# A change to a kernel

A Trainium2 kernel in raw Bass. Each change is traced through the code before it is run; then its result is given, and at the end why.

## The inputs

From the reference program:

~~~python
D_MODEL = 1024
BATCH = 1
SEQ = 512
DEPTH = 1
CTX_LEN = 256
GRID_W = 64
HEAD_DIM = 128
N_Q_HEADS = D_MODEL // HEAD_DIM
N_KV_HEADS = N_Q_HEADS // 4
GQA_GROUP = N_Q_HEADS // N_KV_HEADS
ROPE_AXIS_DIM = HEAD_DIM // 2
ROPE_THETA = 10000.0
Q_BLOCK = 128
CONV_DIM = D_MODEL
CONV_WIDTH = 31
PEER_HEADS = 8
PEER_N_KEYS = 128
PEER_EXPERTS = PEER_N_KEYS * PEER_N_KEYS
PEER_TOPK = 16
PEER_KEY_DIM = 256
PEER_HALF = PEER_KEY_DIM // 2
PEER_CHUNK = 128
N_MOD = 6
EPS = 1e-6
Q_W = N_Q_HEADS * HEAD_DIM
KV_W = N_KV_HEADS * HEAD_DIM
IN_SPLITS = (Q_W, Q_W + KV_W, Q_W + 2 * KV_W, Q_W + 2 * KV_W + 2 * CONV_DIM, Q_W + 2 * KV_W + 2 * CONV_DIM + D_MODEL)
IN_W = IN_SPLITS[-1] + D_MODEL
N_MIXERS = 4
HEAD_DIM_2 = 64
N_Q_HEADS_2 = D_MODEL // HEAD_DIM_2
N_KV_HEADS_2 = 4
GQA_GROUP_2 = N_Q_HEADS_2 // N_KV_HEADS_2
ATTN_Q_DIM = N_Q_HEADS_2 * HEAD_DIM_2
ATTN_KV_DIM = N_KV_HEADS_2 * HEAD_DIM_2
ATTN_IN_DIM = ATTN_Q_DIM + 2 * ATTN_KV_DIM
SWA_WINDOW = 128
def setup_inputs(seed=0):
    out = dict(first_inputs(seed))
    for name, value in second_inputs(seed + 1).items():
        if name != "x":
            out[name + "_2"] = value
    return out
def setup_inputs(seed=0):
    import zlib
    import numpy as np
    out = dict(_drawn_inputs(seed))
    spreads = {}
    factors = {'ctx': 4.949,
     'b_mod': 3.969,
     'norm1_g': 2.966,
     'q_norm_g': 8.0,
     'k_norm_g': 8.0,
     'conv_b': 8.0,
     'conv_ln_g': 3.062,
     'conv_ln_b': 8.0,
     'norm_mix_2': 5.83,
     'norm_ffn_2': 4.054,
     'swa_sinks_2': 30.808}
    for name, (base, spread) in spreads.items():
        noise = np.random.default_rng([zlib.crc32(name.encode()), seed]).standard_normal(out[name].shape)
        drawn = base * np.exp(spread * noise) if base else spread * noise
        out[name] = __import__('jax').numpy.asarray(drawn.astype(out[name].dtype))
    for name, factor in factors.items():
        out[name] = (out[name] * factor).astype(out[name].dtype)
    return out
~~~

## The kernel

This version passes the check below. Parts that the changes do not touch are left out, as marked.

~~~python
from contextlib import ExitStack
import concourse.bass as bass
from concourse import mybir
F32 = mybir.dt.float32
F32R = mybir.dt.float32r
BF16 = mybir.dt.bfloat16
U32 = mybir.dt.uint32
ACT = mybir.ActivationFunctionType
ALU = mybir.AluOpType
AX = mybir.AxisListType
P = 128
D = 1024
KT = D // P
T = 512
TT = T // P
CTX = 256
S1 = T + CTX
ST = S1 // P
NH, NKV = 8, 2
TAPS = 31
PAD = TAPS // 2
GW = T + 2 * PAD
HP = 16
PH = HP // 2
TOPK = 16
NK = 128
# ... lines 27 to 29 left out
EPS = 1e-6
MOD_N = 6 * KT
RAW_SLOTS = 4
MOD1 = 2 * KT
MOD2A = 3 * KT
MOD_RING = RAW_SLOTS
U = MOD1
KV = U + 2 * KT
Q = KV + 4
AO = Q + NH
GC = AO + 2 * KT
CO = GC + KT
WO = CO + KT
# ... lines 43 to 51 left out
RAW = RAW_SLOTS
# ... lines 53 to 57 left out
DT = TT - 1
# ... lines 59 to 61 left out
SMALL = {}
_at = 0
for _name, _n in (("b_mod", MOD_N), ("norm1", KT), ("norm2", KT), ("final1", KT), ("conv_w", KT * TAPS),
                  ("conv_b", KT), ("ln_g", KT), ("ln_b", KT), ("q_g", 1), ("k_g", 1), ("mix", KT), ("ffn", KT),
                  ("final2", KT), ("c", 2 * KT), ("sinks", NH2), ("slopes", NH2), ("ident", P), ("ones", P),
# ... lines 67 to 70 left out
ARENA = 20736
A_G = 0
A_CONV = A_G + KT * GW
A_K = A_CONV + KT * T
A_V = A_K + NKV * S1
A_Q = A_V + ST * 2 * P
A_TMP = A_Q + NH * T
# ... lines 78 to 83 stand in the diff
A_ROT = A_QN + 2 * T
A_VF = A_ROT + 2 * T
A_P = A_X
# ... lines 87 to 89 left out
A_FOLD = A_MOD2 + RAW_SLOTS * D
A_GATE = A_G
A_XEND = A_X + 4608
assert A_XEND <= ARENA
# ... lines 94 to 118 left out
def build(nc, panels, mod2_d, small, xT_d, ctxT_d, rope_d, keys_d, dist_d, w_d, ge_d, out):
    with ExitStack() as ctx:
# ... lines 121 to 125 left out
        raw = sb("raw", [P, RAW, D])
        whi = sb("whi", [P, SPLIT, D], F32R)
        wlo = sb("wlo", [P, SPLIT, D], F32R)
        a_hi = sb("a_hi", [P, KT, T], F32R)
        a_lo = sb("a_lo", [P, KT, T], F32R)
# ... lines 131 to 133 left out
        mod = sb("mod", [P, MOD_N, 2])
        gs1 = sb("gs1", [P, KT])
        gs1c = sb("gs1c", [P, KT])
        gs2 = sb("gs2", [P, KT])
        c_act = sb("c_act", [P, KT, 2])
        token = sb("token", [P, TT + 1])
        tiny = sb("tiny", [P, 64])
        sq = sb("sq", [P, 2, T])
        rstd = sb("rstd", [P, T])
        nt = sb("nt", [P, 2, T])
        ar = sb("ar", [P, ARENA])
        ps = ctx.enter_context(nc.psum_tensor("ps", [P, 8, T], F32))
        def area(at, *dims):
            n = 1
            for d in dims:
                n *= d
            v = ar[:, at:at + n]
            if len(dims) == 2:
                v = v.rearrange("p (a b) -> p a b", a=dims[0])
            elif len(dims) == 3:
                v = v.rearrange("p (a b c) -> p a b c", a=dims[0], b=dims[1])
            return v
        def col(name, i=0, n=1):
            at = SMALL[name][0] + i
            return sm[:, at:at + n]
        ident, ones, perm = col("ident", 0, P), col("ones", 0, P), col("perm", 0, P)
        f32 = lambda ap: ap.bitcast(F32)
        def sems(names):
            return [sem(n) for n in names.split()]
        landed = [sem(f"landed{i}") for i in range(RAW)]
        hi_ready = sem("hi_ready")
        lo_ready = sem("lo_ready")
        used = sem("used")
        bank_done = sem("bank_done")
        bank_free = sem("bank_free")
        small_in, x_in, ctx_in, rope_in, keys_in, dist_in, out_written = sems(
# ... lines 170 to 182 stand in the diff
        sc_ready, top_ready, mx_ready, p_ready, rs_ready, pn_ready, pt_ready, pt_done, pv_ready, ohi_ready, o_ready = sems(
            "sc_ready top_ready mx_ready p_ready rs_ready pn_ready pt_ready pt_done pv_ready ohi_ready o_ready")
        cv_sum, cv_mu, cv_xc, cv_sq, cv_used, cv_rt, cv_rstd, cv_t, cv_act, cv_hi, cv_ready = sems(
            "cv_sum cv_mu cv_xc cv_sq cv_used cv_rt cv_rstd cv_t cv_act cv_hi cv_ready")
        mhi_ready, m_ready = sems("mhi_ready m_ready")
        qk_ready, s_ready, s_done, soft_d, soft_e, picks, pick_ready = sems(
            "qk_ready s_ready s_done soft_d soft_e picks pick_ready")
        zeros_ready, zero_out = sems("zeros_ready zero_out")
# ... lines 191 to 193 left out
        cw_ready, v_added = sems("cw_ready v_added")
        ge_out = [sem(f"ge_out{i}") for i in range(4)]
        wg_in = [sem(f"wg_in{i}") for i in range(4)]
        z_ready, zhi_ready, zlo_ready, y_done, y1_ready, fold_g, fold_s = sems("z_ready zhi_ready zlo_ready y_done y1_ready fold_g fold_s")
        v2_feat, v2_turned, v2_done = sems("v2_feat v2_turned v2_done")
        sc2, bias2, mx2, nmx2, e2, snk2, den2, rec2, pn2, pt2, ptc2, pv2, ohi2, o2 = sems(
            "sc2 bias2 mx2 nmx2 e2 snk2 den2 rec2 pn2 pt2 ptc2 pv2 ohi2 o2")
        gs_ready, up_ready, act_done, dhi_ready, dlo_ready, y2_done, out_done = sems("gs_ready up_ready act_done dhi_ready dlo_ready y2_done out_done")
        g_pad = area(A_G, KT, GW)
        conv = area(A_CONV, KT, T)
        kT = area(A_K, NKV, S1)
        v_tok = area(A_V, ST, 2 * P)
        qT = area(A_Q, NH, T)
        v_feat = area(A_VF, NKV, S1)
# ... lines 208 to 213 stand in the diff
        fold2 = area(A_FOLD, 8, P)
        gate_c = area(A_GATE, KT, T)
        cos, sin = area(A_COS, T), area(A_SIN, T)
        q_n = area(A_QN, 2, T)
        q_rot = area(A_ROT, 2, T)
# ... lines 219 to 229 left out
        v_rows = area(A_VROW, VS, D)
# ... lines 231 to 238 left out
        dist = area(A_DIST, 2, 256)
        s2 = area(A_S2, 3, 1024)
        p2T = area(A_PT2, 2, 512)
        hid = area(A_FF, FT, T)
        rstd1 = area(A_R1, T)
        gain3, root3 = gs1, gs1c
        def z_slot(n):
            return KT - 1 if n == NK - 1 else n % 4
        def r_of(g):
            return g - U if g < EV else g - U - NK
        ROUNDS = 1 + (MOD_RING - MOD1) // RAW
        block = ctx.enter_context(nc.Block())
        @block.sync
        def _(sp):
            sp.dma_start(sm[:, :], small).then_inc(small_in, 16)
            def load(g, u):
                sp.dma_start(raw[:, u, :], panels[g]).then_inc(landed[u], 16)
            def load_dyn(i, g0, u):
                sp.wait_ge(lo_ready, i * 4 + (g0 + u - RAW + 1 - U))
                send(i, g0, u)
            def send(i, g0, u):
                sp.dma_start(raw[:, (g0 + u) % RAW, :],
                             panels[bass.ds(i * 4 + (g0 + u), 1)].rearrange("a p n -> (a p) n")).then_inc(landed[(g0 + u) % RAW], 16)
            for u in range(RAW):
                load(u, u)
# ... lines 264 to 272 stand in the diff
                sp.wait_ge(used, u + 1)
                load(U + u, u)
            with sp.Fori(0, (KV - U - RAW) // 4) as i:
                for u in range(4):
                    load_dyn(i, U + RAW, u)
            for u in range(RAW):
                load_dyn(0, KV, u)
            sp.wait_ge(h_ready, 2 * KT)
            sp.dma_start(area(A_COS, 2, T), rope_d).then_inc(rope_in, 16)
            with sp.Fori(1, (AO + RAW - KV) // 4) as i:
                for u in range(4):
                    load_dyn(i, KV, u)
            sp.wait_ge(zeros_ready, 1)
# ... lines 286 to 346 left out
        def _(pe):
            def panel(g, u, bank, hi, lo, free, ready=None, each=None):
                pe.wait_ge(lo_ready, g + (1 - U))
                pe.wait_ge(bank_free, free)
                for k in range(KT):
                    if ready:
                        pe.wait_ge(ready[0], ready[1] + k + 1)
                    w_h = whi[:, u % SPLIT, k * P:(k + 1) * P]
                    w_l = wlo[:, u % SPLIT, k * P:(k + 1) * P]
                    pe.matmul(bank, w_h, hi[:, k, :], start=(k == 0), stop=False)
                    pe.matmul(bank, w_h, lo[:, k, :], start=False, stop=False)
                    last = pe.matmul(bank, w_l, hi[:, k, :], start=False, stop=(k == KT - 1))
                    if k == KT - 1:
                        last.then_inc(used, 1)
                    if each:
                        each(k)
            def strips(first, count, hi, lo, after=None, ready=None, banks=(0, 1, 2, 3)):
                def four(i, ready=None):
                    for u in range(4):
                        panel(i * 4 + (first + u), u, ps[:, banks[u], :], hi, lo, i * 4 + (r_of(first) + u + 1), ready if u == 0 else None)
                        if after:
                            after(i, u)
                    if after:
                        after(i, 4)
                four(0, ready)
                if count > 4:
                    with pe.Fori(1, count // 4) as i:
                        four(i)
            def norm_stat(n, k, src_width=T, bank=4):
                pe.wait_ge(sq_ready, n * KT + k + 1)
                pe.matmul(ps[:, bank, 0:src_width], ones, sq[:, k % 2, 0:src_width], start=(k == 0),
                          stop=(k == KT - 1)).then_inc(sq_used, 1)
            def norm_stats(n, src_width=T, bank=4):
                for k in range(KT):
                    norm_stat(n, k, src_width, bank)
            def stats_after(n):
                def after(i, u):
# ... lines 384 to 413 stand in the diff
                pe.matmul(bank, w_h, hi, start=first, stop=False)
                pe.matmul(bank, w_h, lo, start=False, stop=False)
                return pe.matmul(bank, w_l, hi, start=False, stop=last)
            def head_stats(n, slot, width=T):
# ... lines 418 to 420 left out
                pe.matmul(ps[:, 4, 0:width], ones, sq[:, slot, 0:width], start=True, stop=True).then_inc(kstat, 1)
# ... lines 422 to 426 left out
            def kv_panel(u):
# ... lines 428 to 432 left out
                for k in range(KT):
                    if u == 0:
                        pe.wait_ge(h_ready, KT + k + 1)
                    last = split3(ps[:, 6 + u // 2, u % 2 * CTX:(u % 2 + 1) * CTX], u, k, b_hi[:, k, 0:CTX], b_lo[:, k, 0:CTX], k == 0, k == KT - 1)
                last.then_inc(used, 1)
            def q_rot(h):
                pe.wait_ge(qn_ready, h + 1)
                pe.wait_ge(ksin, h + 2)
                pe.matmul(ps[:, 5, :], perm, q_n[:, h % 2, :], start=True, stop=True).then_inc(krot, 1)
            def q_stats(h):
                pe.wait_ge(qsq, h + 1)
                if h == 0:
                    pe.wait_ge(krt, 4)
                for t in range(TT):
                    last = pe.matmul(ps[:, 4, h * TT + t:h * TT + t + 1], sq[:, h % 2, t * P:(t + 1) * P], ones[:, 0:1], start=True, stop=True)
                last.then_inc(qstat, 1)
            def turn_values(u):
# ... lines 450 to 454 left out
                for s in range(ST):
                    last = pe.transpose(ps[:, 6 + s // 3, (s % 3) * P:(s % 3 + 1) * P],
# ... lines 457 to 466 left out
            def q_after(i, u):
# ... lines 468 to 470 left out
                if h == 0:
                    head_stats(3, 1, CTX)
                if h == 1:
                    head_rot(1, 1, 4)
                if h:
                    q_rot(h - 1)
                    q_stats(h - 1)
                if 2 <= h < 4:
                    turn_values(h - 2)
# ... lines 480 to 496 stand in the diff
            def att_step(n):
                i, hu, t = n // (2 * TT), n // TT % 2, n % TT
                pe.wait_ge(pn_ready, n + 1)
                for j in range(ST):
                    last = pe.transpose(ps[:, 4 + j // 3, (j % 3) * P:(j % 3 + 1) * P], prob[:, t, j * P:(j + 1) * P], ident)
                last.then_inc(pt_ready, 1)
                if n + 3 < ATT:
                    att_scores(n + 3)
                pe.wait_ge(pt_done, n + 1)
                if t == 0:
                    pe.wait_ge(o_ready, i * 2 + (hu + 1))
                for j in range(ST):
# ... lines 509 to 516 stand in the diff
            with pe.Fori(0, 2 * KT // 4) as i:
                for u in range(4):
                    hi, lo = (a_hi, a_lo) if u % 2 == 0 else (b_hi, b_lo)
                    panel(i * 4 + (AO + u), u, ps[:, u, :], hi, lo, i * 4 + (r_of(AO) + u + 1))
            def gate_panel(k):
                panel(GC + k, k % 4, ps[:, k % 4, :], a_hi, a_lo, r_of(GC) + k + 1)
            gate_panel(0)
# ... lines 524 to 530 stand in the diff
            gate_panel(1)
            gate_panel(2)
            for k in range(KT):
                pe.wait_ge(cv_sq, k + 1)
                pe.matmul(ps[:, 5, :], ones, sq[:, k % 2, :], start=(k == 0), stop=(k == KT - 1)).then_inc(cv_used, 1)
            for k in range(3, KT):
                gate_panel(k)
            def mod2_sums(pair, bank):
                pe.wait_ge(folds2, (pair + 1) * KT)
                for n in (2 * pair, 2 * pair + 1):
# ... lines 541 to 552 stand in the diff
                        pe.wait_ge(keys_in, 16)
                    pe.wait_ge(qk_ready, i * 4 + (v + 1))
# ... lines 555 to 561 stand in the diff
                    last.then_inc(s_ready, 1)
            strips(WQ, HP, b_hi, b_lo, key_scores, (h_ready, 2 * KT))
            strips(EU, NK, b_hi, b_lo)
            pe.wait_ge(bank_free, r_of(EU) + NK + 4)
            def rows(g, u, n, split, hi, lo, first=False, last=False, cols=T, rest=None, slot=None):
                pe.wait_ge(lo_ready, g + (1 - U))
                pe.wait_ge(split, n + 1)
                at = u if slot is None else slot
# ... lines 570 to 590 left out
            for u in range(4):
                n = NK - 4 + u
                last = n == NK - 1
# ... lines 594 to 602 left out
            for u in range(2):
                pe.wait_ge(v2_feat, u + 1)
                for s in range(TT):
                    last = pe.transpose(ps[:, 4 + u, s * P:(s + 1) * P], v2_feat_sb[:, u, s * P:(s + 1) * P], ident)
# ... lines 607 to 611 left out
            def swa_scores(n):
# ... lines 613 to 616 left out
                for r in range(4):
                    dst = ps[:, 2 * (n % 2) + r // 2, (r % 2) * 256 + (P if b == 0 else 0):(r % 2) * 256 + 256]
                    last = pe.matmul(dst, q2[rows_, kt * 4 + r, b * P:(b + 1) * P],
                                     k2[rows_, kt, max(b - 1, 0) * P:(b + 1) * P], start=True, stop=True)
                last.then_inc(sc2, 1)
            def swa_turn(n):
# ... lines 623 to 627 left out
                for s in tiles:
                    for r in range(4):
                        last = pe.transpose(ps[:, 4 + s, r * P:(r + 1) * P], s2[:, n % 3, r * 256 + s * P:r * 256 + (s + 1) * P], ident)
                last.then_inc(pt2, 1)
            def swa_values(n):
# ... lines 633 to 641 left out
                for s in tiles:
                    last = pe.matmul(ps[rows_, 6 + n % 2, :], v2[:, b - 1 + s, kv * HD2:(kv + 1) * HD2], p2T[:, s, :],
# ... lines 644 to 670 left out
        def _(act):
# ... lines 672 to 675 left out
            def hi_next(i, first, u):
                hi(i * 4 + (first + u + 1), first + u + 1, (i + ((first + u + 1) // 4 + ROUNDS)) * 16)
# ... lines 678 to 684 left out
            def norm_sq(n, src, width=T, rt=rstd[:, :], tiles=range(KT), made=None):
                for k in tiles:
                    if made:
                        act.wait_ge(made, k + 1)
                    norm_sq_tile(n, k, src, width)
                act.wait_ge(sq_used, (n + 1) * KT)
                act.activation(rt, ps[:, 4, 0:width], ACT.Sqrt, bias=EPS, scale=1.0 / D).then_inc(rt_ready, 1)
            def norm_hi(n, dst, shift, width=T):
                for k in range(KT):
                    act.wait_ge(nt_ready, n * KT + k + 1)
                    act.activation(dst[:, k, 0:width], nt[:, k % 2, 0:width], ACT.Identity, bias=shift(k)).then_inc(nhi_ready, 1)
            act.wait_ge(small_in, 16)
            c_in = col("c", 0, 2 * KT).rearrange("p (a b) -> p a b", b=2)
# ... lines 698 to 714 stand in the diff
                if n >= KT:
                    k = n - KT
                    act.wait_ge(nt_ready, KT + k + 1)
                    act.activation(b_hi[:, k, 0:CTX], nt[:, k % 2, 0:CTX], ACT.Identity, bias=mod[:, k, 1:2]).then_inc(nhi_ready, 1)
            def head_sq(n, slot, src, width=T):
                act.activation(sq[:, slot, 0:width], src, ACT.Square).then_inc(ksq, 1)
            def head_rt(n, width=T):
# ... lines 722 to 724 left out
                act.activation(rstd[:, 0:width], ps[:, 4, 0:width], ACT.Sqrt, bias=EPS, scale=1.0 / P).then_inc(krt, 1)
# ... lines 726 to 931 left out
            def swa_exp(n):
                o = 16 * (n % 3)
                act.wait_ge(nmx2, 2 * (n + 1))
                for r in range(4):
                    act.activation(s2[:, n % 3, r * 256:(r + 1) * 256], s2[:, n % 3, r * 256:(r + 1) * 256], ACT.Exp,
                                   bias=tiny[:, o + 4 + r:o + 5 + r], accum_out=tiny[:, o + 8 + r:o + 9 + r]).then_inc(e2, 1)
# ... lines 938 to 1001 left out
        def _(dve):
# ... lines 1003 to 1012 left out
            def norm_rstd(n, r=rstd[:, :]):
                dve.wait_ge(rt_ready, n + 1)
                dve.reciprocal(r, r).then_inc(rstd_ready, 1)
                dve.wait_ge(rstd_ready, n + 1)
            def norm_apply(m, src, gain, shift, hi_, lo_, width=T, r=rstd[:, :]):
# ... lines 1018 to 1021 left out
                for k in range(KT):
# ... lines 1023 to 1025 left out
                    elif m:
                        dve.wait_ge(h_ready, m * KT)
# ... lines 1028 to 1031 left out
            def fold(chains_, sem_, base):
                count = len(chains_)
                for k in range(KT):
                    for c, (dst, src, cond) in enumerate(chains_):
                        w, by = src[:, :, k * P:(k + 1) * P], c_act[:, k, cond:cond + 1]
                        if k == 0:
                            dve.tensor_scalar(dst, w, by, None, ALU.mult).then_inc(sem_, 1)
                        else:
# ... lines 1040 to 1062 stand in the diff
            dve.wait_ge(mod_done, 3)
            norm_apply(0, x, lambda k: gs1[:, k:k + 1], lambda k: mod[:, k, 0:1], a_hi, a_lo)
            def tap(tile, j, done_, n, first):
                at = slice(tile, tile + 1) if isinstance(tile, int) else bass.ds(tile, 1)
                src = g_pad[:, at, j:j + T] if isinstance(j, int) else g_pad[:, at, bass.ds(j, T)]
                w = sm[:, bass.ds(tile * TAPS + j + SMALL["conv_w"][0], 1)]
                acc = conv[:, at, :]
                if first:
                    b = sm[:, bass.ds(tile + SMALL["conv_b"][0], 1)]
                    dve.tensor_scalar(acc, src, w, b, ALU.mult, ALU.add).then_inc(done_, 1)
                else:
                    dve.wait_ge(done_, n)
                    dve.scalar_tensor_tensor(acc, src, w, acc, ALU.mult, ALU.add).then_inc(done_, 1)
# ... lines 1076 to 1080 left out
            def ctx_norm(k):
                if k >= 2:
                    dve.wait_ge(h_ready, KT + k - 1)
                else:
                    dve.wait_ge(h_ready, KT)
                dve.scalar_tensor_tensor(nt[:, k % 2, 0:CTX], x_ctx[:, k, :], gs1c[:, k:k + 1], rstd_c, ALU.mult, ALU.mult).then_inc(nt_ready, 1)
            for p in range(KT):
                dve.wait_ge(used, U + 2 * p + 2)
                dve.wait_ge(gate_ready, p + 1)
                dve.tensor_tensor(g_pad[:, p, PAD:PAD + T], sq[:, p % 2, :], ps[:, 2 * p % 4, :], ALU.mult).then_inc(pair_done, 1)
                dve.wait_ge(pair_done, p + 1)
                dve.sem_inc(bank_free, 2)
# ... lines 1093 to 1098 stand in the diff
                    ctx_norm(2 * p - 6)
                for j in range(first + 4, min(first + 8, TAPS)):
                    tap(i, j, tap_done, i * TAPS + j, j == 0)
# ... lines 1102 to 1106 left out
            def head_norm(n, src, gain, dst, width=T):
                dve.wait_ge(krt, n + 1)
                dve.reciprocal(rstd[:, 0:width], rstd[:, 0:width]).then_inc(krstd, 1)
                dve.wait_ge(krstd, n + 1)
                dve.scalar_tensor_tensor(dst, src, gain, rstd[:, 0:width], ALU.mult, ALU.mult).then_inc(kn, 1)
                dve.wait_ge(kn, n + 1)
            def head_turn(m, slot, dst):
                dve.tensor_tensor(q_rot[:, 0, :], q_n[:, slot, :], cos, ALU.mult).then_inc(kcos, 1)
                dve.wait_ge(krot, m + 1)
                dve.tensor_tensor(q_rot[:, 1, :], ps[:, 5, :], sin, ALU.mult).then_inc(ksin, 1)
                dve.wait_ge(kcos, m + 1)
# ... lines 1118 to 1135 stand in the diff
                dve.wait_ge(v_turned, u + 1)
                dve.tensor_copy(v_tok[:, :, u * P:(u + 1) * P].rearrange("p (a s) n -> p a s n", a=2),
                                ps[:, 6:8, 0:3 * P].rearrange("p a (s n) -> p a s n", n=P)).then_inc(v_done, 1)
# ... lines 1139 to 1146 stand in the diff
            dve.reciprocal(q_scale, q_scale).then_inc(qrec, 1)
            dve.wait_ge(qrec, 1)
            dve.tensor_scalar(q_scale, q_scale, P ** -0.5, None, ALU.mult).then_inc(qscale, 1)
            def att_max(n):
                t = n % TT
                h = n // (2 * TT) + NH // 2 * (n // TT % 2)
# ... lines 1153 to 1171 left out
            def att_step(n):
# ... lines 1173 to 1175 left out
                if n < TAPS:
                    tap(3, n, tap_done, n + 3 * TAPS, n == 0)
                if n + 3 < ATT:
                    att_max(n + 3)
                if n < TAPS:
                    tap(6, n, tap6_done, n, n == 0)
                if t == 1 and hu:
# ... lines 1183 to 1192 stand in the diff
            att_lo(NH - 1, NH - 1, 1)
            for p in range(KT):
                dve.wait_ge(used, AO + 2 * p + 2)
                dve.wait_ge(gate_ready, KT + p + 1)
                dve.tensor_tensor(merged[:, p, :], sq[:, p % 2, :], ps[:, 2 * p % 4 + 1, :], ALU.mult).then_inc(co_mul, 1)
                dve.wait_ge(co_mul, p + 1)
                dve.sem_inc(bank_free, 2)
# ... lines 1200 to 1205 stand in the diff
                for n in (2 * pair, 2 * pair + 1):
                    dve.wait_ge(mod2_in[n % 4], (n // 4 + 1) * 16)
                n = 2 * pair
                fold([(fold2[:, n % 8:n % 8 + 2, :], mod2_ring[:, n % 4:n % 4 + 2, :], 0)], folds2, pair * KT)
            dve.wait_ge(cv_sum, 1)
            dve.tensor_scalar(nt[:, 0, :], ps[:, 4, :], 1.0 / D, None, ALU.mult).then_inc(cv_mu, 1)
            dve.wait_ge(cv_mu, 1)
            for k in range(KT):
                dve.tensor_tensor(conv[:, k, :], conv[:, k, :], nt[:, 0, :], ALU.subtract).then_inc(cv_xc, 1)
            for pair in range(3):
                fold_pair(pair)
# ... lines 1217 to 1230 left out
            def merged_lo(k):
                dve.wait_ge(mhi_ready, k + 1)
                dve.tensor_tensor(a_lo[:, k, :], merged[:, k, :], f32(a_hi[:, k, :]), ALU.subtract).then_inc(m_ready, 1)
            dve.wait_ge(bank_free, r_of(CO) + BANKS)
            for k in range(KT):
                dve.wait_ge(used, CO + k + 1)
                dve.tensor_tensor(nt[:, k % 2, :], gate_c[:, k, :], ps[:, k % 4, :], ALU.mult).then_inc(co_mul, 1)
                dve.wait_ge(co_mul, KT + k + 1)
                dve.sem_inc(bank_free, 1)
                dve.tensor_tensor(merged[:, k, :], merged[:, k, :], nt[:, k % 2, :], ALU.add).then_inc(pair_done, 1)
                if k:
                    merged_lo(k - 1)
# ... lines 1243 to 1251 stand in the diff
                        arrived(i, first, u)
                        n = i * 4 + u
                        xn = x[:, bass.ds(n, 1), :]
                        if gain is None:
                            dve.tensor_tensor(xn, ps[:, u, :], xn, ALU.add).then_inc(x_ready, 1)
                        else:
                            dve.scalar_tensor_tensor(xn, ps[:, u, :], mod[:, bass.ds(n + gain, 1), 0], xn, ALU.mult, ALU.add).then_inc(x_ready, 1)
                        dve.wait_ge(x_ready, n + (ready0 + 1))
                        dve.sem_inc(bank_free, 1)
            for k in range(KT):
                done(0, WO, k)
                dve.scalar_tensor_tensor(x[:, k, :], ps[:, k % 4, :], mod[:, 2 * KT + k, 0:1], x[:, k, :], ALU.mult, ALU.add).then_inc(x_ready, 1)
                dve.wait_ge(x_ready, k + 1)
                dve.sem_inc(bank_free, 1)
                if 1 <= k < 5:
# ... lines 1267 to 1274 stand in the diff
            iota16 = col("iota", 0, TOPK)
            flat = lambda ap: ap.rearrange("p a b -> p (a b)")
# ... lines 1277 to 1425 left out
            def add_row(s):
# ... lines 1427 to 1436 left out
                else:
                    dve.wait_ge(v_added, s)
                    dve.scalar_tensor_tensor(y_rows, v_rows[:, s % VS, :], by, y_rows, ALU.mult, ALU.add).then_inc(v_added, 1)
# ... lines 1440 to 1443 left out
            for n in range(NK):
# ... lines 1445 to 1448 left out
                    z_lo(n + 1)
                while added < min(PICKS, max(0, n - 7) * PICKS // (NK - 12)):
# ... lines 1451 to 1457 stand in the diff
                else:
                    dve.wait_ge(used, first_of_next)
            def scaled_lo(m, k, gain):
                dve.wait_ge(nhi_ready, m * KT + k + 1)
                dve.scalar_tensor_tensor(a_lo[:, k, :], x[:, k, :], gain, f32(a_hi[:, k, :]), ALU.mult, ALU.subtract).then_inc(h_ready, 1)
            for k in range(KT):
                await_bank(k, 0, SW)
                dve.scalar_tensor_tensor(x[:, k, :], ps[:, k, :], mod[:, 5 * KT + k, 0:1], x[:, k, :], ALU.mult, ALU.add).then_inc(y_done, 1)
# ... lines 1466 to 1495 left out
            def swa_bias(n):
# ... lines 1497 to 1505 left out
                for r in range(4):
                    h = 8 * kt + 4 * half + r
                    at = P if b == 0 else 0
# ... lines 1509 to 1529 left out
            def swa_lo(n):
# ... lines 1531 to 1533 left out
                at = slice(b * P, (b + 1) * P)
# ... lines 1535 to 1557 left out
            def gate_up(i, first=False):
                for u in range(4):
# ... lines 1560 to 1570 left out
                    else:
                        at = slice(p, p + 1) if isinstance(p, int) else bass.ds(p, 1)
# ... lines 1573 to 1597 left out
            for k in range(KT):
                dve.scalar_tensor_tensor(x[:, k, :], x[:, k, :], col("final2", k), rstd[:, :], ALU.mult, ALU.mult).then_inc(out_done, 1)
        @block.gpsimd
        def _(pool):
            nc.gpsimd.memset(g_pad[:, :, 0:PAD], 0.0)
            nc.gpsimd.memset(g_pad[:, :, PAD + T:GW], 0.0).then_inc(pad_ready, 1)
            pool.wait_ge(small_in, 16)
            def lo(g, u):
                pool.wait_ge(hi_ready, g + (1 - U))
                nc.gpsimd.tensor_tensor(wlo[:, u % SPLIT, :], raw[:, u % RAW, :], f32(whi[:, u % SPLIT, :]), ALU.subtract).then_inc(lo_ready, 1)
            with pool.Fori(0, (AO - U) // 4) as i:
# ... lines 1609 to 1625 stand in the diff
            for u in range(3):
                lo(WQ - 3 + u, u + 1)
# ... lines 1628 to 1637 left out
            def column(s):
                h, k = s // TOPK, s % TOPK
                at = (h * TT + DT) * TOPK + k
# ... lines 1641 to 1666 left out
def kernel(**inputs):
# ... lines 1668 to 1682 left out
    conv_a, conv_b = w_in[qkv:qkv + KT], w_in[qkv + KT:qkv + 2 * KT]
# ... lines 1684 to 1705 left out
        first = d % half < quarter
# ... lines 1707 to 1713 left out
        "b_mod": tiles(a["b_mod"][0]), "norm1": tiles(a["norm1_g"][0]), "norm2": tiles(a["norm2_g"][0]),
        "final1": tiles(a["final_norm_g"]), "conv_w": a["conv_dw"][0].T.reshape(KT, P, TAPS).transpose(1, 0, 2).reshape(P, -1),
        "conv_b": tiles(a["conv_b"][0]), "ln_g": tiles(a["conv_ln_g"][0]), "ln_b": tiles(a["conv_ln_b"][0]),
# ... lines 1717 to 1736 left out
~~~

## The check

Each version is built for the chip and then run in the instruction-level simulator with its race detector on. The run must end, and the outputs must be finite and agree with the reference within bounds. A version can fail by a data race, a semaphore race, a deadlock, NaN or inf, wrong values, a read of memory that it has not written, or a refusal by the build. The simulator fills memory that was never written with NaN and refuses most reads of bytes that still belong to an earlier tile.

## Change 1, to the kernel above

~~~diff
--- before.py
+++ after.py
@@ -78,6 +78,8 @@
 A_X = A_TMP + T
 A_MOD = A_CONV
 A_XCTX = A_MOD + (MOD1 - MOD_RING) * D
+A_ROWS = A_XCTX + KT * CTX + CTX
+assert A_ROWS + 3 * RAW_SLOTS * P <= ARENA
 A_COS = A_X
 A_SIN = A_COS + T
 A_QN = A_SIN + T
@@ -170,13 +172,12 @@
             "small_in x_in ctx_in rope_in keys_in dist_in out_written")
         mod_in = [sem(f"mod_in{i}") for i in range(3)]
         mod2_in = [sem(f"mod2_in{i}") for i in range(4)]
-        c_ready, folds, folds2, summed2, mod_done = sems("c_ready folds folds2 summed2 mod_done")
+        c_ready, folds, folds2, summed2, mod_done, row_ready, cols_done = sems("c_ready folds folds2 summed2 mod_done row_ready cols_done")
         sq_ready, sq_used, rt_ready, rstd_ready, nt_ready, nhi_ready, h_ready = sems(
             "sq_ready sq_used rt_ready rstd_ready nt_ready nhi_ready h_ready")
         x_ready = sem("x_ready")
         gate_ready, pair_done, co_mul = sems("gate_ready pair_done co_mul")
-        pad_ready, tap_done, tap5_done, tap6_done, pool_mul, pool_tap = sems(
-            "pad_ready tap_done tap5_done tap6_done pool_mul pool_tap")
+        pad_ready, tap_done, tap5_done, tap6_done, tap7_done = sems("pad_ready tap_done tap5_done tap6_done tap7_done")
         ksq, kstat, krt, krstd, kn, krot, kcos, ksin, k_done = sems("ksq kstat krt krstd kn krot kcos ksin k_done")
         qn_ready, qsq, qstat, qrt, qrec, qscale = sems("qn_ready qsq qstat qrt qrec qscale")
         v_feat_ready, v_turned, v_done = sems("v_feat_ready v_turned v_done")
@@ -208,6 +209,8 @@
         q_scale = tiny[:, 16:16 + NH * TT]
         x_ctx = area(A_XCTX, KT, CTX)
         rstd_c = area(A_XCTX + KT * CTX, CTX)
+        mod_rows = area(A_ROWS, 3, RAW * P)
+        sq_ctx = area(A_MOD + RAW * D, KT, CTX)
         mod_panels = area(A_MOD, MOD1 - MOD_RING, D)
         fold1 = nt[:, :, :].rearrange("p a b -> p (a b)").rearrange("p (s c n) -> p s c n", s=4, c=2)
         mod2_ring = area(A_MOD2, RAW, D)
@@ -264,9 +267,9 @@
             def load_mod(h):
                 at = slice(MOD_RING + h * RAW, MOD_RING + (h + 1) * RAW)
                 sp.dma_start(mod_panels[:, h * RAW:(h + 1) * RAW, :], panels[at].rearrange("a p n -> p a n")).then_inc(mod_in[h], 16)
-            load_mod(0)
             load_mod(1)
             sp.dma_start(x[:, :, :], xT_d).then_inc(x_in, 16)
+            load_mod(0)
             load_mod(2)
             sp.dma_start(x_ctx, ctxT_d).then_inc(ctx_in, 16)
             for u in range(RAW):
@@ -384,30 +387,47 @@
                     if u < 4 and i * 4 + u:
                         norm_stat(n, i * 4 + u - 1)
                 return after
-            def mod_panel(n, src):
+            def rows_of(g, src):
                 for k in range(KT):
-                    last = pe.matmul(ps[:, 7, 2 * n:2 * n + 2], src[:, k * P:(k + 1) * P], c_act[:, k, :],
+                    last = pe.matmul(ps[0:2, 5 + g % 2, :].rearrange("p (a b) -> p a b", a=RAW), c_act[:, k, :], src[:, :, k * P:(k + 1) * P],
                                      start=(k == 0), stop=(k == KT - 1))
-                last.then_inc(used, 1)
-            def mod_sums(h):
-                for n in range(MOD_RING + h * RAW, MOD_RING + (h + 1) * RAW):
-                    pe.wait_ge(folds, ((n - MOD_RING) // 2 + 1) * 2 * KT)
+                last.then_inc(used, RAW)
+            def turn_rows(g, first):
+                pe.wait_ge(row_ready, g + 1)
+                for j in range(RAW):
+                    at = 2 * (first + j)
+                    last = pe.matmul(ps[:, 7, at:at + 2], mod_rows[0:2, g, j * P:(j + 1) * P], ident[0:2, 0:2], start=True, stop=True)
+                last.then_inc(cols_done, 1)
+            def mod_sums(first):
+                for n in range(first, first + RAW):
+                    pe.wait_ge(folds, ((n - first) // 2 + 1) * 2 * KT)
                     for c in range(2):
                         last = pe.matmul(ps[:, 7, 2 * n + c:2 * n + c + 1], fold1[:, n % 4, c, :], ones[:, 0:1], start=True, stop=True)
                     last.then_inc(used, 1)
             pe.wait_ge(c_ready, 1)
-            for n in range(MOD_RING):
+            for n in range(RAW):
                 pe.wait_ge(landed[n], 16)
-                mod_panel(n, raw[:, n, :])
-            mod_sums(0)
+            rows_of(0, raw)
+            pe.wait_ge(mod_in[1], 16)
+            rows_of(1, mod_panels[:, RAW:2 * RAW, :])
             norm_stats(0)
             pe.wait_ge(mod_in[2], 16)
-            for n in range(MOD_RING + 2 * RAW, MOD1):
-                mod_panel(n, mod_panels[:, n - MOD_RING, :])
-            mod_sums(1)
-            pe.wait_ge(rt_ready, 1)
-            norm_stats(1, CTX)
-            strips(U, 2 * KT, a_hi, a_lo, ready=(h_ready, 0))
+            pe.wait_ge(row_ready, 1)
+            rows_of(2, mod_panels[:, 2 * RAW:3 * RAW, :])
+            turn_rows(0, 0)
+            turn_rows(1, MOD_RING + RAW)
+            mod_sums(MOD_RING)
+            turn_rows(2, MOD_RING + 2 * RAW)
+            def ctx_stats(k):
+                pe.wait_ge(sq_ready, KT + k + 1)
+                if k == 0:
+                    pe.wait_ge(rt_ready, 1)
+                pe.matmul(ps[:, 4, 0:CTX], ones, sq_ctx[:, k, :], start=(k == 0), stop=(k == KT - 1)).then_inc(sq_used, 1)
+            for n in range(2 * KT):
+                panel(U + n, n, ps[:, n % 4, :], a_hi, a_lo, r_of(U) + n + 1, (h_ready, 0) if n == 0 else None)
+                if n == 1:
+                    for k in range(KT):
+                        ctx_stats(k)
             def split3(bank, wu, k, hi, lo, first, last):
                 w_h = whi[:, wu % SPLIT, k * P:(k + 1) * P]
                 w_l = wlo[:, wu % SPLIT, k * P:(k + 1) * P]
@@ -480,17 +500,16 @@
             for h in range(NH):
                 panel(Q + h, h, ps[:, h % 4, :], a_hi, a_lo, r_of(Q) + h + 1)
                 q_after(h // 4, h % 4)
-            q_rot(NH - 1)
-            q_stats(NH - 1)
             pe.wait_ge(v_done, NKV)
-            pe.wait_ge(bank_free, r_of(AO) + 4)
             def att_scores(n):
                 i, hu, t = n // (2 * TT), n // TT % 2, n % TT
                 h, b = i + NH // 2 * hu, 2 * (t % 2)
-                if n == 0:
-                    pe.wait_ge(k_done, 2 + NH)
+                if t == 0:
+                    pe.wait_ge(k_done, 3 + h)
                 if n >= 2:
                     pe.wait_ge(p_ready, n - 1)
+                else:
+                    pe.wait_ge(bank_free, r_of(AO) + 2 * n + 2)
                 pe.matmul(ps[:, b, :], qT[:, h, t * P:(t + 1) * P], kT[:, hu, 0:T], start=True, stop=True)
                 pe.matmul(ps[:, b + 1, 0:CTX], qT[:, h, t * P:(t + 1) * P], kT[:, hu, T:S1], start=True,
                           stop=True).then_inc(sc_ready, 1)
@@ -509,8 +528,11 @@
                     last = pe.matmul(ps[:, 6 + hu, t * P:(t + 1) * P], v_tok[:, j, hu * P:(hu + 1) * P], probT[:, t % 2, j, :],
                                      start=(j == 0), stop=(j == ST - 1))
                 last.then_inc(pv_ready, 1)
-            for n in range(3):
-                att_scores(n)
+            att_scores(0)
+            q_stats(NH - 1)
+            q_rot(NH - 1)
+            att_scores(1)
+            att_scores(2)
             for n in range(ATT):
                 att_step(n)
             pe.wait_ge(o_ready, NH + 2)
@@ -524,7 +546,7 @@
             pe.wait_ge(tap_done, 5 * TAPS)
             pe.wait_ge(tap5_done, TAPS)
             pe.wait_ge(tap6_done, TAPS)
-            pe.wait_ge(pool_tap, TAPS)
+            pe.wait_ge(tap7_done, TAPS)
             for k in range(KT):
                 last = pe.matmul(ps[:, 4, :], ones, conv[:, k, :], start=(k == 0), stop=(k == KT - 1))
             last.then_inc(cv_sum, 1)
@@ -541,12 +563,16 @@
                     pe.matmul(ps[:, bank, n:n + 1], fold2[:, n % 8, :], ones[:, 0:1], start=True, stop=True).then_inc(summed2, 1)
             for k in range(KT):
                 panel(CO + k, k % 4, ps[:, k % 4, :], b_hi, b_lo, r_of(CO) + k + 1, (cv_ready, 0) if k == 0 else None)
-                for pair in ((k,) if k < 4 else (2 * k - 4, 2 * k - 3)):
+                for pair in (range(3) if k == 0 else (k + 2,)):
                     mod2_sums(pair, 6)
-            strips(WO, KT, a_hi, a_lo, stats_after(2), (m_ready, 0))
+            for k in range(KT):
+                panel(WO + k, k, ps[:, k % 4, :], a_hi, a_lo, r_of(WO) + k + 1, (m_ready, 0) if k == 0 else None)
+                if k:
+                    norm_stat(2, k - 1)
+                if k < 2 or k >= 5:
+                    mod2_sums(KT + 2 + k if k < 2 else KT - 1 + k, 6)
             norm_stat(2, KT - 1)
-            for pair in range(MOD2A // 2, (MOD_N - MOD1) // 2):
-                mod2_sums(pair, 6)
+            mod2_sums(2 * KT - 1, 6)
             def key_scores(i, u):
                 for v in ((u - 1,) if 0 < u < 4 else (3,) if u == 4 else ()):
                     if isinstance(i, int) and i == v == 0:
@@ -555,7 +581,7 @@
                     if not isinstance(i, int) or i:
                         pe.wait_ge(s_done, i * 4 + (v - 3))
                     elif v == 2:
-                        pe.wait_ge(mod_done, 6)
+                        pe.wait_ge(mod_done, 7)
                     for t in range(TT):
                         last = pe.matmul(ps[:, 4 + v, t * P:(t + 1) * P], q_key[:, v % 2, t * P:(t + 1) * P],
                                          keys[:, bass.ds(i * 4 + v, 1), :], start=True, stop=True)
@@ -698,17 +724,30 @@
             act.activation(c_act[:, :, :], c_in, ACT.Silu).then_inc(c_ready, 1)
             act.wait_ge(x_in, 16)
             norm_sq(0, x)
-            act.wait_ge(ctx_in, 16)
-            norm_sq(1, x_ctx, CTX, rstd_c)
+            def row_copy(g):
+                act.wait_ge(used, RAW * (g + 1))
+                act.activation(mod_rows[0:2, g, :], ps[0:2, 5 + g % 2, :], ACT.Copy).then_inc(row_ready, 1)
+            for g in range(3):
+                row_copy(g)
             hi(U, 0)
             norm_hi(0, a_hi, lambda k: mod[:, k, 0:1])
+            hi_next(0, U, 0)
+            act.wait_ge(ctx_in, 16)
+            for k in range(KT):
+                act.activation(sq_ctx[:, k, :], x_ctx[:, k, :], ACT.Square).then_inc(sq_ready, 1)
+            act.wait_ge(used, U + 1)
+            hi_next(0, U, 1)
+            act.wait_ge(used, U + 2)
+            act.activation(sq[:, 0, :], ps[:, 1, :], ACT.Sigmoid).then_inc(gate_ready, 1)
+            act.wait_ge(sq_used, 2 * KT)
+            act.activation(rstd_c, ps[:, 4, 0:CTX], ACT.Sqrt, bias=EPS, scale=1.0 / D).then_inc(rt_ready, 1)
             def gates(first, count, bank_of):
                 with act.Fori(0, count // 4) as i:
                     for u in range(4):
                         step(i, first, u)
                         if u % 2:
                             act.activation(sq[:, u // 2, :], ps[:, bank_of(u), :], ACT.Sigmoid).then_inc(gate_ready, 1)
-            for n in range(2 * KT):
+            for n in range(2, 2 * KT):
                 step(n // 4, U, n % 4)
                 if n % 2:
                     act.activation(sq[:, n // 2 % 2, :], ps[:, n % 4, :], ACT.Sigmoid).then_inc(gate_ready, 1)
@@ -1040,23 +1079,19 @@
                             dve.wait_ge(sem_, base + ((k - 1) * count + c + 1))
                             dve.scalar_tensor_tensor(dst, w, by, dst, ALU.mult, ALU.add).then_inc(sem_, 1)
             dve.wait_ge(c_ready, 1)
-            for n in range(MOD_RING, MOD_RING + 2 * RAW, 2):
-                if n % 4 == 0:
-                    dve.wait_ge(mod_in[n // 4 - 1], 16)
-                if n >= MOD_RING + RAW:
-                    dve.wait_ge(used, n - RAW + 2)
-                at = slice(n - MOD_RING, n - MOD_RING + 2)
-                fold([(fold1[:, n % 4:n % 4 + 2, c, :], mod_panels[:, at, :], c) for c in range(2)], folds, (n - MOD_RING) * KT)
+            dve.wait_ge(mod_in[0], 16)
+            for n in range(0, RAW, 2):
+                fold([(fold1[:, n:n + 2, c, :], mod_panels[:, n:n + 2, :], c) for c in range(2)], folds, n * KT)
             norm_rstd(0)
-            norm_rstd(1, rstd_c)
             def add_bias(src, first, last, gains):
                 n, cs = last - first, src.shape[-1] // (last - first)
                 dve.tensor_tensor(mod[:, first:last, 0:cs], src.rearrange("p (n c) -> p n c", c=cs),
                                   col("b_mod", first, n).unsqueeze(2).to_broadcast([P, n, cs]), ALU.add).then_inc(mod_done, 1)
-                dve.wait_ge(mod_done, 1 if first == 0 else 4)
+                dve.wait_ge(mod_done, 1)
                 for dst, at, c, gname in gains:
                     dve.scalar_tensor_tensor(dst[:, :], mod[:, at:at + KT, c], 1.0, col(gname, 0, KT), ALU.add, ALU.mult).then_inc(mod_done, 1)
             dve.wait_ge(used, U)
+            dve.wait_ge(cols_done, 3)
             add_bias(ps[:, 7, 0:2 * MOD1], 0, MOD1, ((gs1, KT, 0, "norm1"), (gs1c, KT, 1, "norm1")))
             dve.sem_inc(bank_free, BANKS)
             dve.sem_inc(o_ready, 2)
@@ -1093,6 +1128,8 @@
                 i, first = p // 4, p % 4 * 8
                 for j in range(first, min(first + 4, TAPS)):
                     tap(i, j, tap_done, i * TAPS + j, j == 0)
+                if p == 3:
+                    norm_rstd(1, rstd_c)
                 if 3 <= p < 7:
                     if p > 3:
                         ctx_low(2 * p - 7)
@@ -1118,18 +1155,27 @@
                 dve.wait_ge(ksin, m + 1)
                 dve.tensor_tensor(dst, q_rot[:, 0, :], q_rot[:, 1, :], ALU.add).then_inc(k_done, 1)
                 dve.wait_ge(k_done, m + 1)
+            early = [0]
+            def early_taps(count):
+                for n in range(early[0], early[0] + count):
+                    tile, j = (2, n) if n < TAPS else (7, n - TAPS)
+                    tap(tile, j, tap_done if tile == 2 else tap7_done, j + 2 * TAPS if tile == 2 else j, j == 0)
+                early[0] += count
             dve.wait_ge(rope_in, 16)
             head_norm(0, ps[:, 0, :], col("k_g"), q_n[:, 0, :])
             dve.sem_inc(bank_free, 1)
             head_norm(1, ps[:, 6, 0:CTX], col("k_g"), kT[:, 0, T:S1], CTX)
+            early_taps(6)
             head_turn(0, 0, kT[:, 0, 0:T])
             head_norm(2, ps[:, 1, :], col("k_g"), q_n[:, 1, :])
             dve.sem_inc(bank_free, 1)
+            early_taps(6)
             for u in range(2):
                 dve.tensor_copy(v_feat[:, u, 0:T], ps[:, 2 + u, :]).then_inc(v_feat_ready, 1)
                 dve.tensor_copy(v_feat[:, u, T:S1], ps[:, 7, u * CTX:(u + 1) * CTX]).then_inc(v_feat_ready, 1)
             dve.wait_ge(v_feat_ready, 4)
             dve.sem_inc(bank_free, 2)
+            early_taps(4)
             head_norm(3, ps[:, 6, CTX:2 * CTX], col("k_g"), kT[:, 1, T:S1], CTX)
             head_turn(1, 1, kT[:, 1, 0:T])
             def take_values(u):
@@ -1139,8 +1185,8 @@
             for h in range(NH):
                 dve.wait_ge(qn_ready, h + 1)
                 head_turn(h + 2, h % 2, qT[:, h, :])
-                for j in range(4 * h, min(4 * h + 4, TAPS)):
-                    tap(2, j, tap_done, j + 2 * TAPS, j == 0)
+                if h < 6:
+                    early_taps(5)
                 if h < 2:
                     take_values(h)
             dve.wait_ge(qrt, 1)
@@ -1183,10 +1229,10 @@
                     att_lo(i * 2, i, 0)
                 elif t == 1 and i:
                     att_lo(i * 2 - 1, i + (NH // 2 - 1), 1)
-            dve.memset(rstd[:, :], 0.0).then_inc(zeros_ready, 1)
             for n in range(3):
                 att_max(n)
                 if n == 1:
+                    dve.memset(rstd[:, :], 0.0).then_inc(zeros_ready, 1)
                     att_recip(0)
             for n in range(ATT):
                 att_step(n)
@@ -1200,6 +1246,9 @@
                 for j in range(4 * p, min(4 * p + 4, TAPS)):
                     tap(4, j, tap_done, 4 * TAPS + j, j == 0)
                     tap(5, j, tap5_done, j, j == 0)
+                left = 2 * TAPS - early[0]
+                for j in range(TAPS - left + 2 * p, min(TAPS - left + 2 * p + 2, TAPS)):
+                    tap(7, j, tap7_done, j, j == 0)
             def fold_pair(pair):
                 if pair >= 4:
                     dve.wait_ge(summed2, 2 * (pair - 3))
@@ -1243,9 +1292,12 @@
                 if 5 + k < MOD2A // 2:
                     fold_pair(5 + k)
             merged_lo(KT - 1)
-            dve.wait_ge(summed2, MOD2A)
-            add_bias(ps[:, 6, 0:MOD2A], MOD1, MOD1 + MOD2A, ((gs2, 4 * KT, 0, "norm2"),))
-            dve.wait_ge(mod_done, 5)
+            def add_mod2(first, count):
+                dve.wait_ge(summed2, first + count)
+                dve.tensor_tensor(mod[:, MOD1 + first:MOD1 + first + count, 0], ps[:, 6, first:first + count],
+                                  col("b_mod", MOD1 + first, count), ALU.add).then_inc(mod_done, 1)
+            add_mod2(0, KT)
+            dve.wait_ge(mod_done, 4)
             def add_to_x(first, count, gain, ready0, arrived):
                 with dve.Fori(0, count // 4) as i:
                     for u in range(4):
@@ -1267,8 +1319,11 @@
                     fold_pair(MOD2A // 2 + k - 1)
             dve.wait_ge(lo_ready, WQ - U)
             lo(WQ, 0)
-            dve.wait_ge(summed2, MOD_N - MOD1)
-            dve.tensor_tensor(mod[:, MOD1 + MOD2A:MOD_N, 0], ps[:, 6, MOD2A:MOD_N - MOD1], col("b_mod", MOD1 + MOD2A, KT), ALU.add).then_inc(mod_done, 1)
+            add_mod2(KT, 2 * KT)
+            dve.wait_ge(mod_done, 5)
+            dve.scalar_tensor_tensor(gs2[:, :], mod[:, 4 * KT:5 * KT, 0], 1.0, col("norm2", 0, KT), ALU.add, ALU.mult).then_inc(mod_done, 1)
+            add_mod2(MOD2A, KT)
+            dve.wait_ge(mod_done, 7)
             norm_rstd(2)
             norm_apply(2, x, lambda k: gs2[:, k:k + 1], lambda k: mod[:, 3 * KT + k, 0:1], b_hi, b_lo)
             held = tiny[:, 56:64]
@@ -1451,7 +1506,6 @@
                     add_row(added)
                     added += 1
             assert added == PICKS
-            dve.wait_ge(mod_done, 6)
             def await_bank(k, layer, first_of_next):
                 if k < KT - 1:
                     dve.wait_ge(bank_done, layer * (KT - 1) + k + 1)
@@ -1609,17 +1663,6 @@
                 for u in range(4):
                     lo(i * 4 + (U + u), u)
             lo(AO, 0)
-            tmp = area(A_TMP, T)
-            pool.wait_ge(pair_done, KT)
-            n = KT - 1
-            for j in range(TAPS):
-                if j:
-                    pool.wait_ge(pool_tap, j)
-                nc.gpsimd.tensor_tensor(tmp, g_pad[:, n, j:j + T], col("conv_w", n * TAPS + j).to_broadcast([P, T]),
-                                        ALU.mult).then_inc(pool_mul, 1)
-                pool.wait_ge(pool_mul, j + 1)
-                nc.gpsimd.tensor_tensor(conv[:, n, :], tmp, conv[:, n, :] if j else col("conv_b", n).to_broadcast([P, T]),
-                                        ALU.add).then_inc(pool_tap, 1)
             with pool.Fori(0, (WQ - AO) // 4 - 1) as i:
                 for u in range(4):
                     lo(i * 4 + (AO + 1 + u), u + 1)
~~~

### Trace

1. Hunks in order.
   - Arena: adds A_ROWS.
   - Semaphores: row_ready, cols_done and tap7_done in; pool_mul and pool_tap out.
   - Views: mod_rows and sq_ctx.
   - SP: load_mod(1) goes ahead of load_mod(0).
   - PE start: rows_of (banks 5, 6), turn_rows (bank 7), mod_sums, ctx_stats (bank 4).
   - PE attention: new waits in att_scores, q_stats/q_rot moved.
   - PE cv_sum: waits tap7_done.
   - PE CO/WO: mod2_sums respread, bank 6. Key scores: mod_done 7.
   - ACT: row_copy, sq_ctx, unrolled first gate.
   - DVE: fewer folds, norm_rstd(1) at p == 3, early_taps, tile 7 taps, memset moved, add_mod2 three times on bank 6, a late wait removed.
   - Pool: tap loop removed.

2. Space. A_MOD = 8*542 = 4336. A_XCTX = 4336+12*1024 = 16624. A_ROWS = 16624+2048+256 = 18928, ending at 20464 of 20736 floats, 1088 bytes below the limit. The printed overlays at 18928 and above are q_rot (18160..19184) and v_feat (19184..20720), both written in the KV phase, after PE's turn_rows. sq_ctx is 8432..10480, over mod_panels slots 4 and 5. Their only reader is rows_of(1), and row_copy(1) waits `used` >= 8 before ACT writes sq_ctx. Conv ends at 8432.

3. Does rows_of give the old numbers? lhsT is c_act[:, k, :] [128,2], rhs is [128,4,128], out is [2,512] fp32, one full bank. turn_rows multiplies [2,128] by ident [2,2] into [128,2], so out[p,c] = rows[c,p]. Columns 0..7, 16..23 and 24..31 come from turns, and 8..15 from mod_sums(4). Each is a single start=True matmul, which clears bits and not data, so neighbours survive.

4. `used`: 4+4+4+4 = 16 = U. SP's waits 1..4 are all met by the first +4, after raw has been read. Folds: bases 0 and 16, PE waits 16, 16, 32, 32. DVE waits `used` U and cols_done 3 before reading bank 7. Bank 5 is reused by g=2 after row_ready 1. fold1 in nt is overwritten only after `used` U.

5. Start-up cycle? ACT's norm_sq(0) needs norm_stats(0), which follows rows_of(1) and needs only DMAs, `c_ready` and ACT's own squares. PE panel 1 needs hi_next(0, U, 0), issued before the ctx squares. ctx_stats needs sq_ready 9..16, produced before ACT waits `used` U+1. DVE meets rt_ready 2 at p == 3, and PE panels up to 7 do not need that DVE step. No cycle shows. The body of `step` is left out.

6. Taps. Early count 6+6+4+6*5 = 46: 31 for tile 2 and 15 for tile 7. Then left = 16, j = 15+2p and 16+2p, last pair 29, 30. tap7_done reaches 31 and tap_done stays in sequence for tile 3. The removed pool wait on pair_done is replaced by DVE's own `dve.wait_ge(pair_done, p + 1)`. gate_c[0] covers only g_pad tile 0, and later gate panels follow PE's tap7 wait.

7. Attention. att_scores(0) waits k_done 3 and bank_free r_of(AO)+2, the release of banks 0 and 1. n=1 waits +4. n=4 (h=4) waits k_done 7, after both K heads. krot for head 0 was issued long before, so k_done 3 can arrive. q_stats and q_rot use banks 4 and 5, which score 0 does not touch.

8. mod2 order. CO: k=0 gives pairs 0,1,2, and k=1..7 gives 3..9. WO: 10, 11, then 12, 13, 14, and 15 at the end. Is there a cycle with fold_pair? Fold 12 needs 18 (pair 8, CO k=6), fold 14 needs 22 (pair 10, after WO 0), fold 15 needs 24 (pair 11, after WO 1). All arrive. The calls for pairs 3 and 4 are left out.

9. Who else is in bank 6 while add_mod2 reads it? Before, DVE waited `summed2` MOD2A = 24, all pairs PE could then write; pair 12 needed a fold that DVE issues later. So that read was alone in the bank. Now `add_mod2(0, KT)` waits only summed2 >= 8, pairs 0..3. The preceding DVE work is merged_lo(7), giving m_ready 8. PE meanwhile leaves panel CO+7 and writes pair 9 (columns 18, 19) needing folds2 80, which DVE gave at k=4. Then panel WO+0 needs m_ready 8, already given before the read, and pair 10 (columns 20, 21) needs fold 10, given at CO k=5. No wait orders pair 9 or pair 10 against DVE's read of ps[:, 6, 0:8].

10. Does another wait close it? `panel` waits lo_ready, bank_free and m_ready. bank_free r_of(WO)+1 was met by CO's release of bank 0. mod_done is awaited by PE only in key_scores. None closes it.

11. The bytes differ (columns 0..7 against 18..21), but both touch one 2 KiB bank, all quadrants. The Trainium skill's PSUM page says a TensorE write and a VectorE read in one bank and quadrant collide even at disjoint columns, and that PSUM must be guarded by bank and quadrant.

12. Second place: `add_mod2(KT, 2 * KT)` waits 24 (pair 11) while PE writes pairs 12 to 15. Pair 15 needs fold 15, given at DVE WO k=4, and norm_stat(2, 7), which follows x_ready 8. DVE reaches its read after lo(WQ, 0), in the same stretch of time. Nothing orders pair 15 against it. The last read waits 32 and is clean.

13. mod_done: 3, 4, 5, 6 (gs2), 7. PE's wait of 7 covers bank 6 before key scores. The removed wait of 6 is covered by DVE's wait of 7. Mod slices 16..23, 24..39 and 40..47 match their readers, so values are right if no collision occurs.

14. Weighing. Arithmetic, counts and space hold. The one fault found is the loss of bank-wide ordering on bank 6, met first at add_mod2(0, KT) against pairs 9 and 10, then again at the second read. It is unordered on every schedule, though the bytes are disjoint, so it bites only where bank sharing is counted. The forecast is a PSUM bank conflict.

Verdict before the run: it fails with a data race (chance of passing: 42 in 100).

### Result

The version failed with a data race.

~~~text
PsumBankConflict: PSUM bank conflict (core 0): DVE READ(ps) and the earlier PE WRITE(ps) both use PSUM bank 6, partitions 0-31, and nothing orders them: the earlier instruction is PE instruction #2138 and engine DVE is only synchronized with PE instructions through #2136.
Prior Instruction I-2788 :  PE Matmult out=[dt.float32@ps_set+3091:[[4096, 128], [1, 1]]] in=[dt.float32@sm_set+546:[[931, 128], [1, 1]], dt.float32@ar_set+12912:[[20736, 128], [1, 128]]] start_tensor_calc=True stop_tensor_calc=True tile_size=(128, 128) tile_position=(0, 0)  update:S[summed2]++1
Current Instruction I-8941 : DVE TensorTensor wait:S[summed2]>=8 out=[dt.float32@mod_set+32:[[96, 128], [2, 8]]] in=[dt.float32@ps_set+3072:[[4096, 128], [1, 8]], dt.float32@sm_set+16:[[931, 128], [1, 8]]] op=AluOpType.add  update:S[mod_done]++1
~~~

## Trying a fix

Steps 9 and 12 found this fault. PE #2138 writes 3091 = 3072 + 19, pair 9's second column; DVE reads 3072..3079 after `summed2` >= 8, ordered only through #2136. A repair can keep each `add_mod2` read out of the bank that pairs not ordered against it write, at both early reads.

~~~diff
--- before.py
+++ after.py
@@ -565,5 +565,5 @@
                 panel(CO + k, k % 4, ps[:, k % 4, :], b_hi, b_lo, r_of(CO) + k + 1, (cv_ready, 0) if k == 0 else None)
                 for pair in (range(3) if k == 0 else (k + 2,)):
-                    mod2_sums(pair, 6)
+                    mod2_sums(pair, 7 if pair < KT // 2 else 6)
             for k in range(KT):
                 panel(WO + k, k, ps[:, k % 4, :], a_hi, a_lo, r_of(WO) + k + 1, (m_ready, 0) if k == 0 else None)
@@ -571,7 +571,7 @@
                     norm_stat(2, k - 1)
                 if k < 2 or k >= 5:
-                    mod2_sums(KT + 2 + k if k < 2 else KT - 1 + k, 6)
+                    mod2_sums(KT + 2 + k if k < 2 else KT - 1 + k, 6 if k < 2 else 7)
             norm_stat(2, KT - 1)
-            mod2_sums(2 * KT - 1, 6)
+            mod2_sums(2 * KT - 1, 7)
             def key_scores(i, u):
                 for v in ((u - 1,) if 0 < u < 4 else (3,) if u == 4 else ()):
@@ -1295,5 +1295,5 @@
             def add_mod2(first, count):
                 dve.wait_ge(summed2, first + count)
-                dve.tensor_tensor(mod[:, MOD1 + first:MOD1 + first + count, 0], ps[:, 6, first:first + count],
+                dve.tensor_tensor(mod[:, MOD1 + first:MOD1 + first + count, 0], ps[:, 6 if first == KT else 7, first:first + count],
                                   col("b_mod", MOD1 + first, count), ALU.add).then_inc(mod_done, 1)
             add_mod2(0, KT)
~~~

Pairs 0 to 3 and 12 to 15 now use bank 7, pairs 4 to 11 bank 6. Pair 12 needs fold 12, issued after DVE's `mod_done` 4, so it follows the first read. Key scores follow `h_ready`, after all three reads. Bank 7 is free since `o_ready` NH + 2. Counts and columns stay. The risk is a left-out user of bank 7, or a later fault that the stop hid. Chance of passing: 83 in 100.

The patched version passed the check.

The passing run confirms the forecast: no other conflict was reported in the patched version in the simulator; the patched version was not run on a chip. The patch cures the fault. Each early `add_mod2` read now has a bank to which TensorE adds nothing unordered, and no wait, early read or other part of the change is given up. Bank 7 being free since `o_ready` NH + 2 leans partly on left-out lines. No run tested the second read's split alone.

## Why change 1 failed

The deciding rule is bank times quadrant, not bytes, as the Trainium skill's PSUM page has it. The removed `dve.wait_ge(summed2, MOD2A)` had protected the first read, since pair 12 needed a fold that DVE issued later. The page reports error 1004 and mostly wrong reader data for such a pair even at disjoint columns, so on a chip this read could return wrong values when the two overlap.

The trace in hindsight. The forecast was right. Step 9 decided it by naming pair 9, columns 18 and 19, against the read of columns 0 to 7. Steps 10 and 11 tested the closing waits and the bank rule. One likely false step: 12, "while PE writes pairs 12 to 15". Pairs 12 and 13 are issued after panels WO+5 and WO+6, ahead of panel WO+7, for which DVE likely waits before `add_mod2(KT, 2 * KT)`; the body of `done` is left out. Pairs 14 and 15 remain open. The failing run stopped before that second place. The patched version lacks it, because sums 24 to 31 go to bank 7 while that read is in bank 6. Step 5 rested on the left-out body of `step`, step 8 on the left-out calls for pairs 3 and 4. The patched version keeps the start-up, tap and attention changes, and the simulator raised nothing there.

To carry over. When one wait for all sums in a PSUM bank is split into earlier partial waits, check whether TensorE may still write other columns of that bank, in the same quadrants, during each VectorE read. Every such write must be ordered either before the read or after it; otherwise the groups need separate banks or separate quadrants.
